# A change to a kernel

A Trainium2 kernel in Tile. Each change is traced through the code before it is run; then its result is given, and at the end why.

## The inputs

From the reference program:

~~~python
D_MODEL = 2048
BATCH = 1
SEQ = 512
DEPTH = 1
ATTN_WIDTH = D_MODEL // 2
ATTN_HEAD_DIM = 128
ATTN_HEADS = ATTN_WIDTH // ATTN_HEAD_DIM
DILATED_BRANCHES = ((128, 1), (512, 4), (2048, 16))
ROPE_THETA = 500000.0
ROPE_DIM = ATTN_HEAD_DIM // 4
HG_WIDTH = D_MODEL - ATTN_WIDTH
HG_EXPAND = 128
HG_HEADS = HG_WIDTH // HG_EXPAND
HG_CHUNK = 64
MIX_WIDTH = ATTN_WIDTH + HG_WIDTH
IN_COLS = 3 * ATTN_WIDTH + 4 * HG_WIDTH
D_FF = 4 * D_MODEL
N_MOD = 6
EPS = 1e-6
kernel_name = 'hybrid_dilated_attn_hgrn2_block'
_drawn_inputs = setup_inputs
def setup_inputs(seed: int = 0) -> dict:
    key = jax.random.key(seed)
    ks = jax.random.split(key, 20)
    f32 = jnp.float32
    nrm = lambda k, shape, scale: jax.random.normal(k, shape, f32) * scale
    gain = lambda k, shape: 1.0 + 0.05 * jax.random.normal(k, shape, f32)
    x = jax.random.normal(ks[0], (BATCH, SEQ, D_MODEL), f32)
    c = jax.random.normal(ks[1], (BATCH, D_MODEL), f32)
    positions = (jnp.arange(SEQ, dtype=jnp.int32)[None, :]
                 + jax.random.randint(ks[2], (BATCH, 1), 0, 4096, dtype=jnp.int32))
    return {
        'x': x,
        'c': c,
        'positions': positions,
        'norm1_w': gain(ks[3], (DEPTH, D_MODEL)),
        'w_ada': nrm(ks[4], (DEPTH, D_MODEL, N_MOD * D_MODEL), 0.5 * D_MODEL ** -0.5),
        'b_ada': nrm(ks[5], (DEPTH, N_MOD * D_MODEL), 0.02),
        'w_in': nrm(ks[6], (DEPTH, D_MODEL, IN_COLS), D_MODEL ** -0.5),
        'q_norm_w': gain(ks[7], (DEPTH, ATTN_HEAD_DIM)),
        'k_norm_w': gain(ks[8], (DEPTH, ATTN_HEAD_DIM)),
        'attn_out_norm_w': gain(ks[9], (DEPTH, ATTN_WIDTH)),
        'hg_lb_logits': nrm(ks[10], (DEPTH + 1, HG_WIDTH), 0.5),
        'hg_norm_w': gain(ks[11], (DEPTH, HG_EXPAND)),
        'w_out': nrm(ks[12], (DEPTH, MIX_WIDTH, D_MODEL), MIX_WIDTH ** -0.5),
        'norm2_w': gain(ks[13], (DEPTH, D_MODEL)),
        'w_ff1': nrm(ks[14], (DEPTH, D_MODEL, D_FF), D_MODEL ** -0.5),
        'w_ff2': nrm(ks[15], (DEPTH, D_FF, D_MODEL), D_FF ** -0.5),
    }
def setup_inputs(seed=0):
    import zlib
    import numpy as np
    out = dict(_drawn_inputs(seed))
    spreads = {}
    factors = {'norm1_w': 4.863,
     'q_norm_w': 8.0,
     'k_norm_w': 8.0,
     'attn_out_norm_w': 31.162,
     'hg_lb_logits': 7.483,
     'hg_norm_w': 7.366,
     'norm2_w': 8.0}
    for name, (base, spread) in spreads.items():
        noise = np.random.default_rng([zlib.crc32(name.encode()), seed]).standard_normal(out[name].shape)
        drawn = base * np.exp(spread * noise) if base else spread * noise
        out[name] = __import__('jax').numpy.asarray(drawn.astype(out[name].dtype))
    for name, factor in factors.items():
        out[name] = (out[name] * factor).astype(out[name].dtype)
    return out
~~~

## The kernel

This version passes the check below. Parts that the changes do not touch are left out, as marked.

~~~python
from contextlib import ExitStack
import concourse.bass as bass
import concourse.tile as tile
from concourse import mybir
from concourse._compat import with_exitstack
from concourse.masks import make_identity
F32 = mybir.dt.float32
F32R = mybir.dt.float32r
I32 = mybir.dt.int32
AF = mybir.ActivationFunctionType
ALU = mybir.AluOpType
AX = mybir.AxisListType
P = 128
D = 2048
S = 512
NK = D // P
NT = S // P
AH = 8
HH = 8
DH = 128
FF = 4 * D
EPS = 1e-6
MAGIC = 12582912.0
# ... lines 24 to 27 left out
NLEV = 6
QS = float(DH) ** -0.5
def _split(nc, pool, src, n=512, eng=None):
    hi = pool.tile([P, 512], F32R, name="whi", tag="whi")[:, 0:n]
    lo = pool.tile([P, 512], F32R, name="wlo", tag="wlo")[:, 0:n]
    nc.scalar.copy(hi, src)
    (eng or nc.vector).tensor_tensor(lo, src, hi.bitcast(F32), op=ALU.subtract)
    return hi, lo
@with_exitstack
def hybrid_block(ctx, tc, x, c, positions, norm1_w, w_ada, b_ada, w_in, q_norm_w, k_norm_w,
                 attn_out_norm_w, hg_lb_logits, hg_norm_w, w_out, norm2_w, w_ff1, w_ff2,
                 lnc, hgmask, inv_freq, out):
    nc = tc.nc
    pe, dve, act, pool = nc.tensor, nc.vector, nc.scalar, nc.gpsimd
    x_t = x[0].rearrange("(t p) d -> p t d", p=P)
    o_t = out[0].rearrange("(t p) d -> p t d", p=P)
# ... lines 44 to 48 left out
    const = ctx.enter_context(tc.tile_pool(name="const", bufs=1))
    pw = ctx.enter_context(ExitStack())
    wr = pw.enter_context(tc.tile_pool(name="wr", bufs=4))
    pa = ctx.enter_context(ExitStack())
    ca = pa.enter_context(tc.tile_pool(name="ca", bufs=1))
    dr = ctx.enter_context(tc.tile_pool(name="dr", bufs=1, space=bass.MemoryType.DRAM))
    ps = ctx.enter_context(tc.tile_pool(name="ps", bufs=4, space=bass.MemoryType.PSUM))
    def bank(name, tag="bg"):
        return ps.tile([P, 512], F32, name=name, tag=tag)
    ident = const.tile([P, P], F32, name="ident")
    make_identity(nc, ident)
    mhalf = const.tile([P, 32], F32, name="mhalf")
    pool.memset(mhalf, -0.5)
    crow = ca.tile([P, P], F32, name="crow", tag="rows")
    nc.sync.dma_start(crow[0:NK], c[0].rearrange("(r p) -> r p", p=P))
    nc.sync.dma_start(crow[NK:2 * NK], norm1_w[0].rearrange("(r p) -> r p", p=P))
    nc.sync.dma_start(crow[2 * NK:P], b_ada[0].rearrange("(r p) -> r p", p=P))
    ps_c = bank("ps_c")
    pe.transpose(ps_c[:, 0:P], crow, ident)
    n1c = const.tile([P, NK], F32, name="n1c")
    dve.tensor_copy(n1c, ps_c[:, NK:2 * NK])
    bcol = const.tile([P, 96], F32, name="bcol")
    dve.tensor_copy(bcol, ps_c[:, 2 * NK:P])
    sc = const.tile([P, NK], F32, name="sc")
    sig_ready = act.activation(sc, ps_c[:, 0:NK], AF.Sigmoid)
    sc_ready = dve.tensor_tensor(sc, ps_c[:, 0:NK], sc, op=ALU.mult)
    rows = ca.tile([P, P], F32, name="rows", tag="rows")
    pool.memset(rows, 0.0)
    posi = ca.tile([NT, P], I32, name="posi")
    pool.dma_start(rows[0:16], norm2_w[0].rearrange("(r p) -> r p", p=P))
    pool.dma_start(rows[16:24], attn_out_norm_w[0].rearrange("(r p) -> r p", p=P))
    pool.dma_start(rows[24:40], hg_lb_logits.rearrange("l (r p) -> (l r) p", p=P))
    pool.dma_start(rows[40:41], hg_norm_w)
    pool.dma_start(posi, positions[0].rearrange("(r p) -> r p", p=P))
    cols = const.tile([P, 48], F32, name="cols")
    n2c, aoc, hgc, posc = cols[:, 0:16], cols[:, 16:24], cols[:, 40:41], cols[:, 44:48]
    rw = ca.tile([P, 2, 32], F32, name="rw")
    wcol = ca.tile([P, 2], F32, name="wcol")
    for i, w in enumerate((q_norm_w, k_norm_w)):
        pool.dma_start(rw[:, i], w[:, 0:32].broadcast_to([P, 32]))
        pool.dma_start(wcol[:, i:i + 1], w.rearrange("o p -> p o"))
    pool.memset(wcol[0:32], 1.0)
    lnc_sb = ca.tile([P, 512], F32, name="lnc_sb")
    pool.dma_start(lnc_sb, lnc)
    hgm = ca.tile([P, NLEV, 32], F32, name="hgm")
    pool.dma_start(hgm, hgmask.rearrange("p (l t) -> p l t", t=32))
    ifq = ca.tile([P, 16], F32, name="ifq")
    pool.dma_start(ifq, inv_freq.broadcast_to([P, 16]))
    def gemv(view, vec, col0, n=512, early=False):
        accs = [(work("acc") if early else gv.tile([P, 512], F32, name="acc"))[:, 0:n] for _ in range(2)]
        nk = 512 // n
        for k0 in range(0, NK, nk):
            raw = spare.pop(0) if early and spare else slot("araw") if early else gv.tile([P, 512], F32, name="araw", bufs=4)
            raw = raw.rearrange("p (k n) -> p k n", n=n)
            nc.sync.dma_start(raw, view[:, k0:k0 + nk, col0:col0 + n])
            for k in range(k0, k0 + nk):
                acc = accs[k % 2]
                if k < 2:
                    dve.tensor_scalar(acc, raw[:, k - k0], vec[:, k:k + 1], None, op0=ALU.mult)
                else:
                    dve.scalar_tensor_tensor(acc, raw[:, k - k0], vec[:, k:k + 1], acc, op0=ALU.mult, op1=ALU.add)
            yield
        gemv.acc = accs
    def run_all(g):
        for _ in g:
            pass
        return gemv.acc
    def to_cols(accs, dst):
        nb = accs[0].shape[1] // P
        parts = 1 if nb == 4 else 2
        if parts == 1:
            dve.tensor_tensor(accs[0], accs[0], accs[1], op=ALU.add)
        yield
        pc = bank("pc")
        for j in range(nb):
            for u in range(parts):
                c = (j * parts + u) * P
                pe.transpose(pc[:, c:c + P], accs[u][:, j * P:(j + 1) * P], ident)
        for j in range(nb):
            c = pc[:, j * parts * P:(j + 1) * parts * P]
            act.activation(c, c, AF.Copy, accum_out=dst[:, j:j + 1])
    g1c = const.tile([P, NK], F32, name="g1c")
    s1c = const.tile([P, NK], F32, name="s1c")
    g2c = const.tile([P, NK], F32, name="g2c")
    s2c = const.tile([P, NK], F32, name="s2c")
    gcol = const.tile([P, NK], F32, name="gcol")
    def mod_cols(kind, b, dst, nw, n=512, early=False):
        for _ in gemv(ada_v, sc, kind * D + b * n, n, early):
            yield
        nb = n // P
        d = dst[:, b * nb:(b + 1) * nb]
        yield from to_cols(gemv.acc, d)
        dve.tensor_tensor(d, d, bcol[:, kind * NK + b * nb:kind * NK + (b + 1) * nb], op=ALU.add)
        if nw is not None:
            mod_cols.last = dve.scalar_tensor_tensor(d, d, 1.0, nw[:, b * nb:(b + 1) * nb], op0=ALU.add, op1=ALU.mult)
        yield
    def mod_rows(kind, dst):
        col = gcol
        for b in range(4):
            yield from mod_cols(kind, b, col, None)
        for _ in range(3):
            yield
        pr = bank("pr")
        pe.transpose(pr[0:NK, 0:P], col, ident)
        row = work("row")
        act.copy(row[0:NK, 0:P], pr[0:NK, 0:P])
        nc.sync.dma_start(dst.rearrange("o (r p) -> (o r) p", p=P), row[0:NK, 0:P])
        yield
    def load_w(view, k0, c0, n=512, eng=None, ahead=True, raws=None):
        with tc.high_priority() if ahead else ExitStack():
            raw = wr.tile([P, 2, n], F32, name="wraw", tag="raw", bufs=4)
            nc.sync.dma_start(raw, view[:, k0:k0 + 2, c0:c0 + n])
            if raws is not None:
                raws[:] = [raw[:, 0], raw[:, 1]]
            return [_split(nc, wr, raw[:, j], n, eng if j else None) for j in range(2)]
    def tok_mm(banks, hi, lo, whi, wlo, first, last):
        for ti in range(NT):
            ts = slice(ti * P, (ti + 1) * P)
            pe.matmul(banks[ti], lhsT=hi[:, ts], rhs=whi, start=first, stop=False)
            pe.matmul(banks[ti], lhsT=hi[:, ts], rhs=wlo, start=False, stop=False)
            pe.matmul(banks[ti], lhsT=lo[:, ts], rhs=whi, start=False, stop=last)
    def ch_mm(banks, hi, lo, whi, wlo, first, last):
        for j in range(len(banks)):
            js = slice(j * P, (j + 1) * P)
            pe.matmul(banks[j], lhsT=whi[:, js], rhs=hi, start=first, stop=False)
            pe.matmul(banks[j], lhsT=whi[:, js], rhs=lo, start=False, stop=False)
            pe.matmul(banks[j], lhsT=wlo[:, js], rhs=hi, start=False, stop=last)
    def rstd_of(dst, ss, n, inv_n):
        dve.tensor_scalar(dst, ss, inv_n, EPS, op0=ALU.mult, op1=ALU.add)
        pool.tensor_tensor(dst, dst, mhalf[:, 0:n], op=ALU.pow)
    io = pa.enter_context(tc.tile_pool(name="io", bufs=30))
    pk = ctx.enter_context(ExitStack())
    gv = pk.enter_context(tc.tile_pool(name="gv", bufs=2))
    wk = pk.enter_context(tc.tile_pool(name="wk", bufs=8))
    atp = pk.enter_context(tc.tile_pool(name="atp", bufs=1))
    sm = pk.enter_context(tc.tile_pool(name="sm", bufs=4))
    edge = ctx.enter_context(tc.tile_pool(name="edge", bufs=1, side="right"))
    edge.tile([P, 24], F32, name="edge_pad")
    ph1 = ctx.enter_context(ExitStack())
    ph0 = ctx.enter_context(ExitStack())
    hp1 = ph1.enter_context(tc.tile_pool(name="hp1", bufs=1, side="right"))
    hp0 = ph0.enter_context(tc.tile_pool(name="hp0", bufs=1, side="right"))
    def slot(name, dt=F32):
        return io.tile([P, 512], dt, name=name, tag="io")
    def work(name, dt=F32):
        return wk.tile([P, 512], dt, name=name, tag="wk")
    def pair(i):
        return [(hp0, hp1)[i % 2].tile([P, S], F32R, name=f"{c}{i}", tag=f"{c}{i}") for c in ("hi", "lo")]
    def split_to(hl, src):
        act.copy(hl[0], src)
        dve.tensor_tensor(hl[1], src, hl[0].bitcast(F32), op=ALU.subtract)
    for i in (*range(0, NK, 2), *range(1, NK, 2)):
        pair(i)
    hhi, hlo, spare = [], [], []
    first_scale = mod_cols(1, 0, g1c, n1c, 256, True)
    for _ in range(8):
        next(first_scale)
    xs = [[slot("xs") for _ in range(4)] for _ in range(NT)]
    ssx = sm.tile([P, NT, 4], F32, name="ssx", bufs=1)
    rx = sm.tile([P, NT], F32, name="rx", bufs=1)
# ... lines 209 to 211 left out
    for q in range(4):
        for ti in range(NT):
            jk = work("jk")
            with tc.issue_after(sc_ready.ins), tc.issue_after(sig_ready.ins):
                if q == 3 and ti % 2:
                    dve.tensor_tensor_reduce(jk, xs[ti][q], xs[ti][q], op0=ALU.mult, op1=ALU.add, scale=1.0, scalar=0.0,
                                             accum_out=ssx[:, ti, q:q + 1])
                else:
                    act.activation(jk, xs[ti][q], AF.Square, accum_out=ssx[:, ti, q:q + 1])
    dve.tensor_reduce(rx, ssx, axis=AX.X, op=ALU.add)
    rstd_of(rx, rx, NT, 1.0 / D)
    run_all(first_scale)
    second_scale = mod_cols(1, 1, g1c, n1c, 256, True)
    spare.extend((hp0, hp1)[k % 2].tile([P, 512], F32, name="araw", tag=f"{c}{k}")
                 for k in range(8, NK) for c in ("hi", "lo"))
    for _ in range(8):
        next(second_scale)
    xnT = []
    for q in range(4):
# ... lines 231 to 235 left out
        for j in range(4):
            pt = bank("ptx")
            for ti in range(NT):
                pe.transpose(pt[:, ti * P:(ti + 1) * P], xs[ti][q][:, j * P:(j + 1) * P], ident)
            t = slot("xnT")
            act.copy(t, pt)
            xnT.append(t)
    def first_groups(c_f, c_q, before, after):
        bt = [bank("prj", tag="mm") for _ in range(4)]
        bc = [bank("prc") for _ in range(2)]
        for k0 in range(0, NK, 2):
            before(k0)
            wt = load_w(win_v, k0, c_f, ahead=False)
            wc = load_w(win_v, k0, c_q, 256, None, ahead=False)
            for j in range(2):
                k = k0 + j
# ... lines 252 to 255 left out
    def scale_block(k0):
        if k0 == 0:
            run_all(second_scale)
        elif k0 < 14:
            run_all(mod_cols(1, k0 // 2 + 1, g1c, n1c, 256, True))
        for k in (k0, k0 + 1):
            scaled(k)
    def shift_start(k0):
        if k0 == 14:
            for _ in range(12):
                bg_step()
    shift_done, behind = set(), []
    def shift_gen(b):
        yield from mod_cols(0, b, s1c, None, 512, True)
        shift_done.add(b)
    def shift_block(k0):
        behind.extend((k0, k0 + 1))
        for _ in range(8):
            bg_step()
        while k0 == NK - 2 and len(shift_done) < 4:
            bg_step()
        for k in [k for k in behind if k // 4 in shift_done]:
            shifted(k)
            behind.remove(k)
    def scaled(k):
        for l, t in zip((hhi, hlo), pair(k)):
            l.append(t)
        act.activation(xnT[k], xnT[k], AF.Copy, scale=g1c[:, k:k + 1])
        act.copy(hhi[k], xnT[k])
        dve.tensor_tensor(hlo[k], xnT[k], hhi[k].bitcast(F32), op=ALU.subtract)
    def shifted(k):
        act.activation(hhi[k], xnT[k], AF.Identity, bias=s1c[:, k:k + 1])
        act.activation(xnT[k], xnT[k], AF.Identity, bias=s1c[:, k:k + 1])
        dve.tensor_tensor(hlo[k], xnT[k], hhi[k].bitcast(F32), op=ALU.subtract)
    bgw = []
    def bg_step():
        while bgw:
            try:
                return next(bgw[0])
            except StopIteration:
                bgw.pop(0)
    tasks = []
    def tick(n=1):
        for _ in range(n):
            while tasks:
                try:
                    next(tasks[0])
                    break
                except StopIteration:
                    tasks.pop(0)
    owed = [0.0]
    def project(c0, mm, rate=1.85, after=None):
        banks = [bank("prj", tag="mm") for _ in range(4)]
        for k0 in range(0, NK, 2):
            for j, (whi, wlo) in enumerate(load_w(win_v, k0, c0, 512, None)):
                k = k0 + j
                mm(banks, hhi[k], hlo[k], whi, wlo, k == 0, k == NK - 1)
                tick()
                owed[0] += rate
# ... lines 315 to 323 left out
    def split_mix():
        if len(mixp) == NK or mix[korder[len(mixp)]] is None:
            return False
        mixp.append(pair(len(mixp)))
        split_to(mixp[-1], mix[korder[len(mixp) - 1]])
        return True
    def split_early(k):
        if k >= 8 and len(mixp) < k - 1:
            split_mix()
    def evac(banks, name):
        ts = []
        for ti in range(NT):
            t = slot(name)
            with tc.high_priority():
                act.copy(t, banks[ti])
            ts.append(t)
        return ts
    def qk_norm(ts, i, rs):
        for ti in range(NT):
            jk = wk.tile([P, 512], F32, name="jk", tag="ev", bufs=2)
            for h in range(4):
                hs = slice(h * DH, (h + 1) * DH)
                act.activation(jk[:, hs], ts[ti][:, hs], AF.Square, accum_out=rs[:, ti, h:h + 1])
            tv = ts[ti].rearrange("p (h d) -> p h d", d=DH)
            x1, x2 = tv[:, :, 0:16], tv[:, :, 16:32]
            r = sm.tile([P, 4, 4, 16], F32, name="rot", bufs=2)
# ... lines 350 to 365 left out
    def qk(c0, name, i):
        ts = evac(project(c0, tok_mm), name)
        rs = sm.tile([P, NT, 4], F32, name=f"rs{i}", bufs=2)
        bgw.insert(0, qk_norm(ts, i, rs))
        return ts if i else (ts, rs)
    def attention(qr, ks, vs):
        qs, rsq = qr
        place = {3: (0, 0), 2: (1, 0), 0: (1, 384), 1: (2, 0)}
        def heads_t(h):
            tT = []
            for i, src in enumerate((qs, ks)):
                pt = bank("ptq")
                for ti in range(NT):
                    pe.transpose(pt[:, ti * P:(ti + 1) * P], src[ti][:, h * DH:(h + 1) * DH], ident)
                t = work("qT")
                act.activation(t, pt, AF.Copy, scale=wcol[:, i:i + 1])
                tT.append(t)
            return tT
        def scores(h, qT, kT):
            lsum = sm.tile([P, NT], F32, name="lsum")
            m = sm.tile([P, NT], F32, name="m")
# ... lines 387 to 416 left out
        def values(h, p_sb, lsum):
            hs = slice(h * DH, (h + 1) * DH)
            po = bank("po")
            for ti in range(NT):
                b, o = place[ti]
                for sj in range(ti + 1):
                    pe.matmul(po[:, ti * P:(ti + 1) * P], lhsT=p_sb[b][:, o + sj * P:o + (sj + 1) * P],
                              rhs=vs[sj][:, hs], start=sj == 0, stop=sj == ti)
            dve.reciprocal(lsum, lsum)
            for ti in range(NT):
                dve.tensor_scalar(qs[ti][:, hs], po[:, ti * P:(ti + 1) * P], lsum[:, ti:ti + 1], None, op0=ALU.mult)
# ... lines 428 to 442 left out
    def attention_out(aos):
        ssa = sm.tile([P, NT, 2], F32, name="ssa", bufs=1)
        ra = sm.tile([P, NT], F32, name="ra", bufs=1)
        for ti in range(NT):
            for u in range(2):
                jk = wk.tile([P, 512], F32, name="jk", tag="ev", bufs=2)
# ... lines 449 to 459 left out
    def to_mix(k, src, hs, wcol):
        pt = bank("ptm")
        for ti in range(NT):
            pe.transpose(pt[:, ti * P:(ti + 1) * P], src[ti][:, hs], ident)
        mix[k] = slot("mix")
        act.activation(mix[k], pt, AF.Identity, scale=wcol)
    at_bufs = []
    def forget(hd, src, f, bias=0.0):
        act.activation(f, src, AF.Sigmoid, bias=bias)
        dve.tensor_scalar(f, f, omlb[:, hd:hd + 1], lb[:, hd:hd + 1], op0=ALU.mult, op1=ALU.add)
    def hgrn_q(ht):
# ... lines 471 to 477 left out
        for q in qs:
            sg = wk.tile([P, 512], F32, name="sg", tag="ev", bufs=2)
# ... lines 480 to 482 left out
        return qs
    def blocks32(dst, lhs, rhs):
        for b in range(16):
            r0 = (b % 4) * 32
            bs = slice(b * 32, b * 32 + 32)
            pe.matmul(dst[r0:r0 + 32, (b // 4) * 32:(b // 4) * 32 + 32], lhsT=lhs[:, bs], rhs=rhs[:, bs],
                      start=True, stop=True)
    def hgrn_head(h, f, q, vs, ss):
        hs = slice(h * DH, (h + 1) * DH)
        AT = at_bufs[h % 2]
        far_sb = atp.tile([P, 6, P], F32, name="far_sb")
# ... lines 494 to 496 left out
        near = sm.tile([P, 4, 32], F32, name="near", bufs=2)
        def level(L):
            with tc.high_priority(offset=400):
                return level_ops(L)
# ... lines 501 to 517 left out
        def masked(src, l0, nl):
            mt = work("mt")[:, 0:nl * P].rearrange("p (l b t) -> p l b t", l=nl, t=32)
            for l in range(nl):
                dve.tensor_tensor(mt[:, l], src[:, l], hgm[:, l0 + l:l0 + l + 1].broadcast_to([P, 4, 32]), op=ALU.mult)
            if nl == 4:
                dve.tensor_tensor(mt[:, 0:2], mt[:, 0:2], mt[:, 2:4], op=ALU.add)
            return mt
# ... lines 525 to 580 left out
        for i, at in enumerate(((0, 1), (2, 3), (0, 2), (0, 3), (1, 2), (1, 3))):
# ... lines 582 to 592 left out
    def hgrn(fs, qs, vs, rs):
        ss = sm.tile([P, 4, NT], F32, name="hss", bufs=2)
        for h in range(4):
            yield from hgrn_head(h, fs[h], qs[h], vs, ss)
        rstd_of(rs.rearrange("p t h -> p (t h)"), ss.rearrange("p t h -> p (t h)"), 16, 1.0 / DH)
    def hg_gate(ht):
# ... lines 599 to 605 left out
        for g in gs:
            sg = wk.tile([P, 512], F32, name="sg", tag="ev", bufs=2)
# ... lines 608 to 610 left out
        return gs
    def hg_out(ht, gs, os_, rs):
        for _ in range(3):
            yield
        for h in range(4):
            hs = slice(h * DH, (h + 1) * DH)
            for ti in range(NT):
                dve.scalar_tensor_tensor(gs[ti][:, hs], os_[h][:, ti * P:(ti + 1) * P], rs[:, h, ti:ti + 1],
                                         gs[ti][:, hs], op0=ALU.mult, op1=ALU.mult)
            yield
            to_mix(8 + ht * 4 + h, gs, hs, hgc)
# ... lines 622 to 624 left out
    gate1 = dr.tile([1, D], F32, name="gate1")
    gate2 = dr.tile([1, D], F32, name="gate2")
# ... lines 627 to 630 left out
    for i in range(2):
        at = ca.tile([P, 4, P], F32, name=f"AT{i}")
        pool.memset(at, 0.0)
        at_bufs.append(at)
    def keep(banks, name, scale=1.0):
        ts = []
        for b in banks:
            t = slot(name)
            act.activation(t, b, AF.Copy, scale=scale)
            ts.append(t)
        return ts
    def shift_through(col0):
        yield from gemv(win_v, s1c, col0, early=col0 < 4096 + 512)
        col = sm.tile([P, 8], F32, name="scol", bufs=2)
        yield from to_cols(gemv.acc, col[:, 0:4])
        for h in range(4):
            if col0 == 3072:
                dve.tensor_scalar(col[:, 4 + h:5 + h], col[:, h:h + 1], QS, None, op0=ALU.mult)
                sg = wk.tile([P, 512], F32, name="sg", tag="ev", bufs=2)
                act.activation(sg, hq0[h], AF.Sigmoid, scale=1.0 / QS, bias=col[:, h:h + 1])
                dve.scalar_tensor_tensor(hq0[h], hq0[h], col[:, 4 + h:5 + h], sg, op0=ALU.add, op1=ALU.mult)
            else:
# ... lines 653 to 659 left out
    with tc.issue_after(mod_cols.last.ins):
        posf = ca.tile([NT, P], F32, name="posf")
        dve.tensor_copy(posf, posi)
        ps_v = bank("ps_v")
        pe.transpose(ps_v[:, 0:P], rows, ident)
        pe.transpose(ps_v[:, P:P + NT], posf, ident[0:NT, 0:NT])
        dve.tensor_copy(cols[:, 0:41], ps_v[:, 0:41])
        dve.tensor_copy(posc, ps_v[:, P:P + NT])
        lbm = ca.tile([P, 8], F32, name="lbm")
        lbe = ca.tile([P, 16], F32, name="lbe")
        lb = ca.tile([P, 8], F32, name="lb")
        omlb = ca.tile([P, 8], F32, name="omlb")
# ... lines 672 to 680 left out
        rot_w = ca.tile([P, 2, 4, NT, 16], F32, name="rot_w")
# ... lines 682 to 709 left out
        for i in range(2):
            for j, (tab, h) in enumerate(((cosT, 0), (sinT, 1), (cosT, 1), (sinT, 0))):
                w = rw[:, i:i + 1, h * 16:(h + 1) * 16].broadcast_to([P, NT, 16])
                pool.tensor_tensor(rot_w[:, i, j], tab, w, op=ALU.mult)
    bt, bc = first_groups(4096 + 512, 3072 + 256, lambda k0: None, shift_block)
    f1 = keep(bt, "f")
    hq0 += keep(bc, "gq", QS)
    later.insert(0, shift_through(4096 + 512))
    ordered = ctx.enter_context(ExitStack())
    ordered.enter_context(tc.manual_schedule(engines={mybir.EngineType.PE}))
    hrs = [sm.tile([P, 4, NT], F32, name=f"hrs{i}", bufs=1) for i in range(2)]
# ... lines 721 to 743 left out
    def project_out(q, rate, after):
        banks = [bank("prj", tag="bg" if q % 2 and i < 2 else "mm") for i in range(4)]
        for i0 in range(0, NK, 2):
            for j, (whi, wlo) in enumerate(load_w(wout_v, korder[i0], q * 512)):
                i = i0 + j
                while q == 0 and len(mixp) <= i:
# ... lines 750 to 761 left out
    def nothing(i):
        pass
    banks = project_out(0, 0, nothing)
# ... lines 765 to 768 left out
    up = pw.enter_context(tc.tile_pool(name="up", bufs=1))
    xr = pw.enter_context(tc.tile_pool(name="xr", bufs=4))
    up_ = ctx.enter_context(ExitStack())
    gp = up_.enter_context(tc.tile_pool(name="gp", bufs=1))
    x1p = up_.enter_context(tc.tile_pool(name="x1p", bufs=1))
    gv = up_.enter_context(tc.tile_pool(name="gv2", bufs=2))
    wk = gv
    gate1_bc = gp.tile([P, D], F32, name="gate1_bc", tag="gate")
# ... lines 777 to 780 left out
    x1 = [[x1p.tile([P, 512], F32, name=f"x1_{ti}_{q}") for q in range(4)] for ti in range(NT)]
    x1d = dr.tile([S, D], F32, name="x1d").rearrange("(t p) d -> p t d", p=P)
    ss2 = const.tile([P, NT, 4], F32, name="ss2")
    r2 = const.tile([P, NT], F32, name="r2")
    uT = [up.tile([P, S], F32, name=f"u{k}") for k in range(NK)]
    h2 = [None] * NK
    def x1_transposed(q, tag):
        yield
        yield
        for j in range(4):
            k = q * 4 + j
            pt = bank("pt2", tag=tag)
            for ti in range(NT):
                pe.transpose(pt[:, ti * P:(ti + 1) * P], x1[ti][q][:, j * P:(j + 1) * P], ident)
            act.activation(uT[k], pt, AF.Copy, scale=g2c[:, k:k + 1])
            yield
    def u_split(k):
        if k < 12:
            h2[k] = pair(k)
            split_to(h2[k], uT[k])
    def residual(q, banks):
        qs_ = slice(q * 512, (q + 1) * 512)
        with tc.high_priority():
            for ti in (2, 3, 0, 1) if q % 2 else range(NT):
                act.copy(x1[ti][q], banks[ti])
        for ti in range(NT):
            t = x1[ti][q]
            dve.tensor_tensor(t, t, gate1_bc[:, qs_], op=ALU.mult)
            dve.tensor_tensor(t, t, xin[ti], op=ALU.add)
            act.activation(xin[ti], t, AF.Square, accum_out=ss2[:, ti, q:q + 1])
            pool.dma_start(x1d[:, ti, qs_], t)
    for q in range(4):
        xin = []
        for ti in range(NT):
            t = xr.tile([P, 512], F32, name="xin", tag="x")
# ... lines 816 to 819 left out
        residual(q, banks)
        tasks.append(x1_transposed(q, "bg" if q < 3 else "mm"))
    while bgw:
        bg_step()
    dve.tensor_reduce(r2, ss2, axis=AX.X, op=ALU.add)
    rstd_of(r2, r2, NT, 1.0 / D)
    def first_hidden():
        banks = [bank("f1") for _ in range(4)]
        accs = [gv.tile([P, 512], F32, name="acc") for _ in range(2)]
        rbc = gv.tile([P, 512], F32, name="rbc", bufs=1)
        raws = []
        for k0 in range(0, NK, 2):
            for j, (whi, wlo) in enumerate(load_w(ff1_v, k0, 0, 512, None, raws=raws)):
                k = k0 + j
                if k >= 12:
# ... lines 835 to 837 left out
                if k < 2:
                    dve.tensor_scalar(accs[k], raws[j], s2c[:, k:k + 1], None, op0=ALU.mult)
                else:
                    dve.scalar_tensor_tensor(accs[k % 2], raws[j], s2c[:, k:k + 1], accs[k % 2], op0=ALU.mult, op1=ALU.add)
                if 2 <= k < 8:
                    tick()
                if k == 8:
                    pr = bank("prow", tag="mm")
                    for ti in range(NT):
                        pe.transpose(pr[:, ti * P:(ti + 1) * P], r2[:, ti:ti + 1].broadcast_to([P, P]), ident)
                    act.copy(rbc, pr)
                if k >= 8:
                    for i in range((k - 8) * 2, (k - 8) * 2 + 2):
                        if i <= k:
                            h2_finish(i, rbc)
        bias = sm2
        run_all(to_cols(accs, bias))
        for j in range(4):
            r = xr.tile([P, 512], F32, name="relu", tag="x")
            dve.tensor_tensor(r, banks[j], rbc, op=ALU.mult)
            act.activation(r, r, AF.Relu, bias=bias[:, j:j + 1])
            yield r
    def h2_finish(k, rbc):
        dve.tensor_tensor(uT[k], uT[k], rbc, op=ALU.mult)
        act.activation(h2[k][0], uT[k], AF.Identity, bias=s2c[:, k:k + 1])
        act.activation(uT[k], uT[k], AF.Identity, bias=s2c[:, k:k + 1])
        dve.tensor_tensor(h2[k][1], uT[k], h2[k][0].bitcast(F32), op=ALU.subtract)
    def hidden(g):
        banks = [bank("f1", tag="mm" if g % 2 else "bg") for _ in range(4)]
        for k0 in range(0, NK, 2):
            for j, (whi, wlo) in enumerate(load_w(ff1_v, k0, g * 512)):
                k = k0 + j
                ch_mm(banks, *h2[k], whi, wlo, k == 0, k == NK - 1)
                if 2 <= k < 14:
                    tick()
        for j in range(4):
            r = xr.tile([P, 512], F32, name="relu", tag="x")
            act.activation(r, banks[j], AF.Relu)
            yield r
    NG = FF // 512
    FORMS = 7
    PLAIN = 4
    KG = 4
    def forms_in_dram(name, n, forms=FORMS):
        return [dr.tile([n * forms * P, 512], F32, name=f"{name}_{c}d").rearrange("(g i p) n -> g i p n", i=forms, p=P)
                for c in ("hi", "lo")]
    fparts, hparts = forms_in_dram("f", NG), forms_in_dram("h", KG, 8)
    def split_out(fs, a, b, stage, in_place, dst):
        hi = stage()[:, 0:b - a]
        lo = fs[:, a:b].bitcast(F32R) if in_place else stage()[:, 0:b - a]
        act.copy(hi, fs[:, a:b])
        dve.tensor_tensor(lo, fs[:, a:b], hi.bitcast(F32), op=ALU.subtract)
        for d, t in zip(dst, (hi, lo)):
            pool.dma_start(d.rearrange("i p n -> p i n"), t.rearrange("p i a t -> p i (a t)").bitcast(F32))
    def make_forms(fs, dst, g, stage, in_place=False):
        a21, a11, a22, a12, s1, s2, s4 = (fs[:, i] for i in range(FORMS))
        dve.tensor_tensor(s1, a21, a22, op=ALU.add)
        dve.tensor_tensor(a21, a11, a21, op=ALU.subtract)
        dve.tensor_tensor(s2, s1, a11, op=ALU.subtract)
        dve.tensor_tensor(s4, a12, s2, op=ALU.subtract)
        yield
        for a, b in ((0, 2), (2, 4), (4, 6), (6, 7)):
            split_out(fs, a, b, stage, in_place, [d[g, a:b] for d in dst])
            yield
    def block(fs, j):
        return fs[:, j % 2 * 2:j % 2 * 2 + 2, j // 2]
    def halves(t):
        return t.rearrange("p (s t) -> p s t", t=256)
    def plain_forms():
        return stg.tile([P, FORMS, 2, 256], F32, name="fs", bufs=1)
    def plain_stage():
        return stg.tile([P, 2, 2, 256], F32R, name="part", bufs=5)
    def input_forms(u):
        xf = stg.tile([P, 4, 2, 256], F32, name="xf", bufs=1)
        s1, s2, s4, s3 = (xf[:, i] for i in range(4))
        for a in range(2):
            ev, od = (halves(uT[4 * u + 2 * a + e]) for e in range(2))
            a21, a11, a22, a12 = ev[:, 0], ev[:, 1], od[:, 0], od[:, 1]
            dve.tensor_tensor(s1[:, a], a21, a22, op=ALU.add)
            dve.tensor_tensor(s3[:, a], a11, a21, op=ALU.subtract)
            dve.tensor_tensor(s2[:, a], s1[:, a], a11, op=ALU.subtract)
            dve.tensor_tensor(s4[:, a], a12, s2[:, a], op=ALU.subtract)
            for d, t in zip(hparts, h2[4 * u + 2 * a]):
                pool.dma_start(d[u, 1, :, a * 256:(a + 1) * 256], t[:, 256:512].bitcast(F32))
        yield
        for a in (0, 2):
            split_out(xf, a, a + 2, plain_stage, False, [d[u, 4 + a:6 + a] for d in hparts])
            yield
    sm2 = const.tile([P, 4], F32, name="f1bias")
    st_ = ctx.enter_context(ExitStack())
    for g in range(PLAIN):
        rs = list(hidden(g) if g else first_hidden())
        if g == 0:
            up_.close()
            stg = st_.enter_context(tc.tile_pool(name="stg", bufs=1, reuse_waits="tile"))
        fs = plain_forms()
        for j, r in enumerate(rs):
            dve.tensor_tensor(block(fs, j), halves(r), halves(r), op=ALU.mult)
        for _ in make_forms(fs, fparts, g, plain_stage):
            pass
        if g == 0:
            tasks.extend(input_forms(u) for u in range(KG))
    while tasks:
        tick()
    st_.close()
    pw.close()
    ph0.close()
    s_ = {}
    pools = {}
    for n, b in (("raw12", 4), ("spl3", 1), ("s15", 1), ("raw22", 4), ("spl1", 1), ("spl2", 1), ("s67", 1), ("raw21", 4),
                 ("fs2", 1), ("stA", 3), ("raw11", 4), ("spl0", 1), ("stB", 1), ("fp", 4)):
        pools[n] = ctx.enter_context(tc.tile_pool(name=n, bufs=b, reuse_waits="tile"))
        if n[0:2] in ("s1", "s6"):
            for i in n[1:3]:
                for t in range(2):
                    s_[int(i), t] = pools[n].tile([P, 512], F32, name=f"s{i}{t}")
# ... lines 954 to 957 left out
    NC = NG // KG
    def operand(src, c, i):
        if src is hparts and i in (4, 2):
            half = slice(256, 512) if i == 2 else slice(0, 256)
            return [[[h2[4 * u + 2 * a + 1][j][:, half] for a in range(2)] for u in range(KG)] for j in range(2)]
        out_ = [[], []]
        for h in range(0, KG, 2):
            for o, d, n in zip(out_, src, "hl"):
                t = pools["fp"].tile([P, 2, 2, 256], F32R, name=f"F{n}")
                g = KG * c + h
                slot_ = (hslot_of if src is hparts else slot_of)[i]
                pool.dma_start(t.rearrange("p g a t -> p g (a t)").bitcast(F32),
                               d[g:g + 2, slot_].rearrange("g p n -> p g n"))
                o.extend([t[:, u, a] for a in range(2)] for u in range(2))
        return out_
    def weights(view, g0, c0, order):
        w = {}
        second = ((1, 1), (0, 1)) if order[1] == 3 else ((0, 1), (1, 1))
        with tc.high_priority():
            for e, n in ((0, 0), *second, (1, 0)):
                for u in range(KG):
                    w[u, e, n] = raw = pools[f"raw{e + 1}{n + 1}"].tile([P, 2, 512], F32, name="raw2")
                    nc.sync.dma_start(raw, view[:, g0 + u, e, :, c0 + n * 512:c0 + (n + 1) * 512])
        return w
    split_done, cast_done = [], []
    def sum_of(dst, a, b, first):
        with tc.issue_after(split_done[7].ins) if first else ExitStack():
            dve.tensor_tensor(dst, a, b, op=ALU.subtract)
    def part(i, u, w, first):
        b11, b12, b21, b22 = (w[u, e, n] for e in range(2) for n in range(2))
        if i == 5:
            sum_of(b11, b12, b11, first)
        if i == 6:
            sum_of(b11, b22, b11, first)
# ... lines 992 to 996 left out
        hi = pools[f"spl{u}"].tile([P, 2, 512], F32R, name="vhi")
        lo = pools[f"spl{u}"].tile([P, 2, 512], F32R, name="vlo")
        cast_done.append(act.copy(hi, src))
        split_done.append(dve.tensor_tensor(lo, src, hi.bitcast(F32), op=ALU.subtract))
        return hi, lo
    def product(i, src, c, w, tag, by_tile, first, early):
        banks = [bank("f2", tag=tag) for _ in range(2)]
        fh, fl = operand(src, c, i)
        def mm(u, whi, wlo, ts_):
            for a in range(2):
                for t in ts_:
                    ts = slice(t * P, (t + 1) * P)
                    first, end = u + a == 0, u + a == KG
                    pe.matmul(banks[t], lhsT=fh[u][a][:, ts], rhs=whi[:, a], start=first, stop=False)
                    pe.matmul(banks[t], lhsT=fh[u][a][:, ts], rhs=wlo[:, a], start=False, stop=False)
                    pe.matmul(banks[t], lhsT=fl[u][a][:, ts], rhs=whi[:, a], start=False, stop=end)
        if by_tile:
            ws = [part(i, u, w, first) for u in range(KG)]
            for t in range(2):
                for u in range(KG):
                    mm(u, *ws[u], (t,))
        else:
            for u in range(KG):
                with tc.high_priority() if early else ExitStack():
                    ws = part(i, u, w, first)
                mm(u, *ws, range(2))
                if u == KG - 1 or src is hparts:
                    tick()
        return banks
    staged = [0]
    def stage():
        staged[0] += 1
        return pools["stB" if staged[0] % 4 == 0 else "stA"].tile([P, 2, 2, 256], F32R, name="part2")
    def turn(b, n, cs):
        fs = pools["fs2"].tile([P, FORMS, 2, 256], F32, name="fs2")
        for j in (0, 2, 1, 3):
            pt = bank("pt3")
            for ti in range(NT):
                pe.transpose(pt[:, ti * P:(ti + 1) * P], cs[((5, 7), (6, 1))[ti // 2][1 - n]][ti % 2][:, j * P:(j + 1) * P],
                             ident)
            act.activation(block(fs, j), halves(pt), AF.Relu)
            if j >= 2:
                v = fs[:, (j - 2) * 2:(j - 2) * 2 + 2]
                act.activation(v, v, AF.Square)
        yield
        yield from make_forms(fs, fparts, 2 * b + n, stage, True)
    def combine(i, t, b, cs, third):
        s1, s5, s6, s7 = (cs[j][t] for j in (1, 5, 6, 7))
        if i in (1, 5):
            act.copy(cs[i][t], b)
        if i == 6:
            dve.tensor_tensor(s6, s1, b, op=ALU.add)
        if i == 7:
            dve.tensor_tensor(s7, s6, b, op=ALU.add)
            dve.tensor_tensor(s6, s6, s5, op=ALU.add)
            dve.tensor_tensor(s5, s5, s7, op=ALU.add)
            if third:
                dve.tensor_tensor(s6, s6, third[t], op=ALU.add)
        if i == 3 and not third:
            dve.tensor_tensor(s6, s6, b, op=ALU.add)
        if i == 4:
            dve.tensor_tensor(s7, s7, b, op=ALU.subtract)
        if i == 2:
            dve.tensor_tensor(s1, s1, b, op=ALU.add)
    def turned(*a):
        tasks.append(turn(*a))
        while len(tasks) > 1:
            tick()
        tick()
    def after(cs):
        return {1: cs[5], 5: cs[6], 6: cs[1], 7: cs[7]}
    cs = {i: [s_[i, t] for t in range(2)] for i in (1, 5, 6, 7)}
    for b in range(PLAIN // 2, NG // 2):
        first = b == PLAIN // 2
        w = weights(ff1_s, 0, b * 1024, first_order if first else order)
        third = None
        if not first:
            before, cs = cs, after(cs)
        for j, i in enumerate(first_order if first else order):
            banks = product(i, hparts, 0, w, "bg" if first and j < 2 else "mm", False, first, first and j < 2)
            if first and i == 3:
                third = banks
# ... lines 1079 to 1088 left out
    late = ctx.enter_context(tc.tile_pool(name="late", bufs=1, side="right", reuse_waits="tile"))
    accs7 = {(i, t): late.tile([P, 512], F32, name=f"a{i}{t}") for i in (3, 4, 2) for t in range(2)}
# ... lines 1091 to 1093 left out
    sums = {(r, n, t): late.tile([P, 512], F32, name=f"d{r}{n}{t}") for r in range(2) for n in range(2) for t in range(2)}
    gates = []
    def gated(y, q, r, n, t):
        d = sums[r, n, t]
        dve.tensor_tensor(y, y, gates[q][:, n], op=ALU.mult)
        dve.tensor_tensor(d, d, y, op=ALU.add)
    def place(q, r, n, t):
        return slice(2 - 2 * r + t, 3 - 2 * r + t), slice(q * 1024 + n * 512, q * 1024 + (n + 1) * 512)
    def residual_in(q):
        if not gates:
            t = pools["fs2"].tile([P, FORMS, 2, 256], F32, name="gate2", tag="fs2")
            gates.extend(t[:, 2 * i:2 * i + 2].rearrange("p i a t -> p i (a t)") for i in range(2))
        act.dma_start(gates[q], gate2[:, q * 1024:(q + 1) * 1024].rearrange("o (n c) -> o n c", n=2)
                      .broadcast_to([P, 2, 512]))
        for (r, n, t), d in sums.items():
            ti, cs = place(q, r, n, t)
            act.dma_start(d, x1d[:, ti, cs].rearrange("p o n -> p (o n)"))
    def store(q, r, n, t):
        ti, cs = place(q, r, n, t)
        nc.sync.dma_start(o_t[:, ti, cs].rearrange("p o n -> p (o n)"), sums[r, n, t])
    def finish(q, i, t, b):
        A = {j: accs7[j, t] for j in order}
        if i != 2:
            dve.tensor_tensor(A[i], A[i], b, op=ALU.add)
        if i == 1:
            dve.tensor_tensor(A[2], A[2], A[1], op=ALU.add)
            gated(A[2], q, 0, 0, t)
        if i == 6:
            dve.tensor_tensor(A[6], A[6], A[1], op=ALU.add)
        if i == 7:
            dve.tensor_tensor(A[7], A[7], A[6], op=ALU.add)
            dve.tensor_tensor(A[6], A[6], A[5], op=ALU.add)
            dve.tensor_tensor(A[5], A[5], A[7], op=ALU.add)
            gated(A[5], q, 1, 1, t)
            store(q, 1, 1, t)
        if i == 3:
            dve.tensor_tensor(A[3], A[3], A[6], op=ALU.add)
            gated(A[3], q, 0, 1, t)
            store(q, 0, 1, t)
        if i == 4:
            dve.tensor_tensor(A[4], A[7], A[4], op=ALU.subtract)
            gated(A[4], q, 1, 0, t)
            store(q, 1, 0, t)
        if i == 2:
            dve.tensor_tensor(A[1], b, gates[q][:, 0], op=ALU.mult)
            dve.tensor_tensor(sums[0, 0, t], sums[0, 0, t], A[1], op=ALU.add)
            store(q, 0, 0, t)
    for q in range(2):
        for c in range(NC):
            w = weights(ff2_s, c * KG, q * 1024, order)
            for j, i in enumerate(order):
                banks = product(i, fparts, c, w, "mm", i == 2 and c == NC - 1, False, False)
                if q + c == 0 and i == 5:
                    turned(NG // 2 - 1, 0, cs)
                for t in range(2):
                    if c == 0:
                        act.copy(accs7[i, t], banks[t])
                    elif c < NC - 1:
                        dve.tensor_tensor(accs7[i, t], accs7[i, t], banks[t], op=ALU.add)
                    else:
                        finish(q, i, t, banks[t])
            if c == 1:
                with tc.issue_after(cast_done[-1].ins):
                    residual_in(q)
    ordered.close()
_INS = ['x', 'c', 'positions', 'norm1_w', 'w_ada', 'b_ada', 'w_in', 'q_norm_w', 'k_norm_w', 'attn_out_norm_w',
        'hg_lb_logits', 'hg_norm_w', 'w_out', 'norm2_w', 'w_ff1', 'w_ff2']
_OUTS = [((1, S, D), 'float32')]
def _constants():
    import numpy as np
    t = np.arange(P)[:, None]
# ... lines 1165 to 1180 left out
    return {"lnc": lnc, "hgmask": np.tile(m, (4, 1)), "inv_freq": inv}
def _program(arrays):
    import concourse.bacc as bacc
    nc = bacc.Bacc("TRN2", target_bir_lowering=False, num_devices=1)
    args = [nc.dram_tensor(n, a.shape, mybir.dt.from_np(a.dtype), kind="ExternalInput").ap()
            for n, a in arrays.items()]
    args.append(nc.dram_tensor("out_0_dram", _OUTS[0][0], F32, kind="ExternalOutput").ap())
    with tile.TileContext(nc, schedule_with_timeline_sim=True) as tc:
        hybrid_block(tc, *args)
    return nc
def kernel(**inputs):
    import numpy as np
    from concourse.bass_utils import run_bass_kernel_spmd
    arrays = {f"in_{n}_dram": np.ascontiguousarray(inputs[n]) for n in _INS}
    arrays.update({f"in_{n}_dram": np.ascontiguousarray(a) for n, a in _constants().items()})
    nc = _program(arrays)
    r = run_bass_kernel_spmd(nc, [arrays], core_ids=[0])
    return r.results[0]["out_0_dram"]
~~~

## The check

Each version is built for the chip and then run in the instruction-level simulator with its race detector on. The run must end, and the outputs must be finite and agree with the reference within bounds. A version can fail by a data race, a semaphore race, a deadlock, NaN or inf, wrong values, a read of memory that it has not written, or a refusal by the build. The simulator fills memory that was never written with NaN and refuses most reads of bytes that still belong to an earlier tile. Tile gives a tile its slot at its first write; tiles of one tag take their slots in the order in which the code first writes them, while other ready work may be reordered; a deadlock over slots is found when the kernel is built.

## Change 1, to the kernel above

~~~diff
--- before.py
+++ after.py
@@ -113,13 +113,13 @@
         for _ in g:
             pass
         return gemv.acc
-    def to_cols(accs, dst):
+    def to_cols(accs, dst, tag="bg"):
         nb = accs[0].shape[1] // P
         parts = 1 if nb == 4 else 2
         if parts == 1:
             dve.tensor_tensor(accs[0], accs[0], accs[1], op=ALU.add)
         yield
-        pc = bank("pc")
+        pc = bank("pc", tag=tag)
         for j in range(nb):
             for u in range(parts):
                 c = (j * parts + u) * P
@@ -851,12 +851,10 @@
                         if i <= k:
                             h2_finish(i, rbc)
         bias = sm2
-        run_all(to_cols(accs, bias))
+        run_all(to_cols(accs, bias, "mm"))
         for j in range(4):
-            r = xr.tile([P, 512], F32, name="relu", tag="x")
-            dve.tensor_tensor(r, banks[j], rbc, op=ALU.mult)
-            act.activation(r, r, AF.Relu, bias=bias[:, j:j + 1])
-            yield r
+            dve.tensor_tensor(banks[j], banks[j], rbc, op=ALU.mult)
+            yield banks[j], bias[:, j:j + 1]
     def h2_finish(k, rbc):
         dve.tensor_tensor(uT[k], uT[k], rbc, op=ALU.mult)
         act.activation(h2[k][0], uT[k], AF.Identity, bias=s2c[:, k:k + 1])
@@ -871,9 +869,7 @@
                 if 2 <= k < 14:
                     tick()
         for j in range(4):
-            r = xr.tile([P, 512], F32, name="relu", tag="x")
-            act.activation(r, banks[j], AF.Relu)
-            yield r
+            yield banks[j], 0.0
     NG = FF // 512
     FORMS = 7
     PLAIN = 4
@@ -882,14 +878,15 @@
         return [dr.tile([n * forms * P, 512], F32, name=f"{name}_{c}d").rearrange("(g i p) n -> g i p n", i=forms, p=P)
                 for c in ("hi", "lo")]
     fparts, hparts = forms_in_dram("f", NG), forms_in_dram("h", KG, 8)
-    def split_out(fs, a, b, stage, in_place, dst):
+    def split_out(fs, a, b, stage, in_place, dst, behind=None):
         hi = stage()[:, 0:b - a]
         lo = fs[:, a:b].bitcast(F32R) if in_place else stage()[:, 0:b - a]
         act.copy(hi, fs[:, a:b])
         dve.tensor_tensor(lo, fs[:, a:b], hi.bitcast(F32), op=ALU.subtract)
-        for d, t in zip(dst, (hi, lo)):
-            pool.dma_start(d.rearrange("i p n -> p i n"), t.rearrange("p i a t -> p i (a t)").bitcast(F32))
-    def make_forms(fs, dst, g, stage, in_place=False):
+        with tc.issue_after(behind[-1].ins) if behind else ExitStack():
+            for d, t in zip(dst, (hi, lo)):
+                pool.dma_start(d.rearrange("i p n -> p i n"), t.rearrange("p i a t -> p i (a t)").bitcast(F32))
+    def make_forms(fs, dst, g, stage, in_place=False, behind=None):
         a21, a11, a22, a12, s1, s2, s4 = (fs[:, i] for i in range(FORMS))
         dve.tensor_tensor(s1, a21, a22, op=ALU.add)
         dve.tensor_tensor(a21, a11, a21, op=ALU.subtract)
@@ -897,12 +894,18 @@
         dve.tensor_tensor(s4, a12, s2, op=ALU.subtract)
         yield
         for a, b in ((0, 2), (2, 4), (4, 6), (6, 7)):
-            split_out(fs, a, b, stage, in_place, [d[g, a:b] for d in dst])
+            split_out(fs, a, b, stage, in_place, [d[g, a:b] for d in dst], behind)
             yield
     def block(fs, j):
         return fs[:, j % 2 * 2:j % 2 * 2 + 2, j // 2]
     def halves(t):
         return t.rearrange("p (s t) -> p s t", t=256)
+    def squared(fs, banks):
+        for j in (0, 2, 1, 3):
+            act.activation(block(fs, j), halves(banks[j][0]), AF.Relu, bias=banks[j][1])
+            if j in (2, 3):
+                v = fs[:, (j - 2) * 2:(j - 2) * 2 + 2]
+                act.activation(v, v, AF.Square)
     def plain_forms():
         return stg.tile([P, FORMS, 2, 256], F32, name="fs", bufs=1)
     def plain_stage():
@@ -931,8 +934,7 @@
             up_.close()
             stg = st_.enter_context(tc.tile_pool(name="stg", bufs=1, reuse_waits="tile"))
         fs = plain_forms()
-        for j, r in enumerate(rs):
-            dve.tensor_tensor(block(fs, j), halves(r), halves(r), op=ALU.mult)
+        squared(fs, rs)
         for _ in make_forms(fs, fparts, g, plain_stage):
             pass
         if g == 0:
@@ -966,8 +968,8 @@
                 t = pools["fp"].tile([P, 2, 2, 256], F32R, name=f"F{n}")
                 g = KG * c + h
                 slot_ = (hslot_of if src is hparts else slot_of)[i]
-                pool.dma_start(t.rearrange("p g a t -> p g (a t)").bitcast(F32),
-                               d[g:g + 2, slot_].rearrange("g p n -> p g n"))
+                loads.append(pool.dma_start(t.rearrange("p g a t -> p g (a t)").bitcast(F32),
+                                            d[g:g + 2, slot_].rearrange("g p n -> p g n")))
                 o.extend([t[:, u, a] for a in range(2)] for u in range(2))
         return out_
     def weights(view, g0, c0, order):
@@ -979,7 +981,7 @@
                     w[u, e, n] = raw = pools[f"raw{e + 1}{n + 1}"].tile([P, 2, 512], F32, name="raw2")
                     nc.sync.dma_start(raw, view[:, g0 + u, e, :, c0 + n * 512:c0 + (n + 1) * 512])
         return w
-    split_done, cast_done = [], []
+    split_done, cast_done, loads = [], [], []
     def sum_of(dst, a, b, first):
         with tc.issue_after(split_done[7].ins) if first else ExitStack():
             dve.tensor_tensor(dst, a, b, op=ALU.subtract)
@@ -1029,17 +1031,16 @@
         return pools["stB" if staged[0] % 4 == 0 else "stA"].tile([P, 2, 2, 256], F32R, name="part2")
     def turn(b, n, cs):
         fs = pools["fs2"].tile([P, FORMS, 2, 256], F32, name="fs2")
+        banks = [None] * 4
         for j in (0, 2, 1, 3):
             pt = bank("pt3")
             for ti in range(NT):
                 pe.transpose(pt[:, ti * P:(ti + 1) * P], cs[((5, 7), (6, 1))[ti // 2][1 - n]][ti % 2][:, j * P:(j + 1) * P],
                              ident)
-            act.activation(block(fs, j), halves(pt), AF.Relu)
-            if j >= 2:
-                v = fs[:, (j - 2) * 2:(j - 2) * 2 + 2]
-                act.activation(v, v, AF.Square)
-        yield
-        yield from make_forms(fs, fparts, 2 * b + n, stage, True)
+            banks[j] = pt, 0.0
+        squared(fs, banks)
+        yield
+        yield from make_forms(fs, fparts, 2 * b + n, stage, True, loads if 2 * b + n == NG - 2 else None)
     def combine(i, t, b, cs, third):
         s1, s5, s6, s7 = (cs[j][t] for j in (1, 5, 6, 7))
         if i in (1, 5):
@@ -1152,7 +1153,7 @@
                         dve.tensor_tensor(accs7[i, t], accs7[i, t], banks[t], op=ALU.add)
                     else:
                         finish(q, i, t, banks[t])
-            if c == 1:
+            if c == 1 - q:
                 with tc.issue_after(cast_done[-1].ins):
                     residual_in(q)
     ordered.close()
~~~

### Trace

**1. Hunks in order.**
- `to_cols` gains `tag="bg"`, which chooses the PSUM tag of `pc`.
- `first_hidden` passes "mm". It scales `banks[j]` in place on VectorE and yields (bank, bias column). The `relu` tiles of tag "x" go.
- `hidden` yields (bank, 0.0), and its ScalarE Relu into "x" goes.
- `split_out` and `make_forms` gain `behind`, which puts the two Pool stores under `tc.issue_after`.
- `squared` is new: Relu from four banks into `fs`, then two in-place Squares.
- The plain loop calls `squared(fs, rs)` in place of four DVE multiplies.
- `operand` appends each Pool load to `loads`, created beside `cast_done`.
- `turn` fills four `pt3` banks (tag bg) and then calls `squared`. It passes `loads` only for group 14.
- `residual_in(q)` moves from `c == 1` to `c == 1 - q`.

**2. Does `pc` in "mm" find a slot?** Pool `ps` has bufs=4 and two tags, so 8 banks. In `first_hidden` the four `f1` banks take all of bg. They now stay live until `squared`, which runs after `list(...)` returns. A `pc` in bg would need one of them, but it is in mm. The printed mm users before it are the projection banks, the four `pt2` of `x1_transposed(3, "mm")` and `prow`. Each `pt2` is read by `act.activation(uT[k], pt, ...)` and `prow` by `act.copy(rbc, pr)`, all traced before `pc`. The six ticks at k=2..7 cover that generator's two bare yields and its four j trips. Some lines of `first_hidden` are left out, but `h2_finish` needs `uT` complete in any case. `pc` is then read by four accumulating copies, so hidden(1) can take four mm slots. PE keeps trace order, and every slot that PE waits for is freed by earlier-traced work.

**3. Is the in-place multiply legal and ordered?** `dve.tensor_tensor(banks[j], banks[j], rbc, ...)` has one PSUM tensor input, one SBUF input and an fp32 PSUM output. The Trainium skill's PSUM page forbids two PSUM tensor inputs and narrow writes, and neither occurs. Both operands start at partition 0. The bank's last matmul (k=15, inside the partly unseen loop) is traced before it. Tile orders PE, DVE and ACT on the same tile, so no two engines meet in the bank.

**4. Does anything outlive `up_.close()`?** `rbc` and `accs` are in `gv2`, which closes there. `list(first_hidden())` exhausts the generator first, so all four reads of `rbc` and the transposes of `accs` are already traced. What travels on is `banks[j]` in `ps` and `bias = sm2` in `const`. `sm2` is assigned before the g loop, and its four columns are written by the `accum_out` copies. No carried reference points into a closed pool.

**5. `squared` by hand.** `block(fs, j)` is `fs[:, j % 2 * 2:j % 2 * 2 + 2, j // 2]`.
- j=0 writes forms 0:2, a=0.
- j=2 writes forms 0:2, a=1, and then squares `fs[:, 0:2]`, both halves written.
- j=1 writes forms 2:4, a=0.
- j=3 writes forms 2:4, a=1, and then squares `fs[:, 2:4]`.

Source `halves(bank)` is [P,2,256] and so is the block. Relu computes func(in + bias), so group 0 gives relu(bank·rbc + bias), as before. The others use 0.0. Every element is squared once. Slots 4..6 are written by `make_forms` as s1, s2, s4 before `split_out` reads them. The values match the removed form, with Square in place of a product; the skill lists square in the 1 ULP budget.

**6. Can holding the plain banks for `fs` close a circle?** `fs` has bufs=1. The banks are g=0 bg, g=1 mm, g=2 bg, g=3 mm. squared(1) waits for the last readers of fs(0): DVE sums, casts and subtractions, whose stage tiles are freed by Pool stores. None of these needs a PSUM bank or a later PE result. hidden(2) needs the bg banks that squared(0) reads, and hidden(3) the mm banks that squared(1) reads. At the next phase, products j<2 take 2+2 bg banks after squared(2), and later ones take mm after squared(3). The chain always runs backward in the trace.

**7. Four `pt3` at once.** Previously each was read before the next in the trace; now all four `pt3` are filled in the trace before the first read. bufs=4 is enough for that if no other bg holder is read later than the turn. The candidate is `third`, the banks of product 3 in the first block, possibly in bg. They are read in `combine` at i == 7. Turn n=1 reads cs[5] and cs[6], and n=0 reads cs[7] and cs[1]. The former are final only after i=7, the latter after 4 and 2. The lines calling `turned` in that loop are left out, yet valid operands require `third` to be consumed by then for n=1. In the printed call `turned(NG // 2 - 1, 0, cs)` all ff2 products use mm, so bg holds only older `pt3`, read by older `squared` calls.

**8. Are the transposes' sources overwritten early?** All sixteen transposes of a turn are still traced in the first tick, before the generator yields. Later writes to `cs`, including `act.copy(accs7[i, t], banks[t])` after the printed call, are traced after them, so Tile adds the write-after-read waits.

**9. `issue_after` with `loads`.** NG=16, so `behind` applies at 2b+n=14, that is b=7, n=0. The parameter shadows the outer list `behind`. `loads` is assigned before any call of `operand`, and by then it is filled. Each `split_out` takes the latest load traced, on Pool, the same queue as the stores. Could that load need the store? It was traced earlier. It waits for fp slots read by earlier products and for data of its own c; group 14 is read at c=3 (groups 12..15). Ticks for fparts come at `u == KG - 1`, after that product's last `mm`, so the fp readers are traced too. For a split in c=0 or c=1 the edge points backward. Is data order lost? The edge is NoSync and additional, and the DRAM dependency from store to the c=3 load remains. Stage tiles stA (3) and stB (1) only live longer.

**10. Is the task finished before c=3?** After its first tick the turn needs one for the sums and four for splits. Seven products at c=1 alone supply seven ticks, so the group 14 stores are traced before c=3's loads. The `gate2` tile in `fs2`, first written at the end of q=0, c=1, is likewise traced after the last `fs2` reader.

**11. `residual_in(1)` at c=0.** For q=0, c == 1 is unchanged. For q=1 it runs after the c=0 products. The `sums` it overwrites were last read by `store(0, ...)` in q=0, c=3, traced earlier, so the DMA waits for those stores. `gates[1]` is another slice of the tile, `t[:, 2:4]`, and `gates[0]` keeps its own. The results of c=0..2 of q=1 go only to `accs7`; `finish` at c=3 reads `sums` after the load. `cast_done[-1]` is an earlier ScalarE instruction on the issuing engine of `act.dma_start`, so that edge also points backward.

**12. Weighing.** No fault was found. The riskiest new access is the four-bank hold in bg, in `first_hidden` and in `turn`. It is closed by `run_all(to_cols(accs, bias, "mm"))` for the first and by the ff2 products' "mm" tag for the printed turn. What remains is the unseen calls of `turned` and the `.ins` of the Pool loads. A pass is expected.

Verdict before the run: it passes the check (chance of passing: 90 in 100).

### Result

The version passed the check. It also gave the right result on a Trainium2 chip.

## Why change 1 passed

A near version deadlocked:

~~~text
DeadlockException: Deadlock detected!
Tile pc_10990 (needed by I-10991, InstMatmult from kernel.py::126) is waiting for a slot of tag 'bg' of pool 'ps' (bufs=4); all of that tag's slots are held by f1_10584, f1_10585, f1_10586, f1_10587.
Tile whi_11137 (needed by I-11139, InstTensorCopy from kernel.py::33) is waiting for a slot of tag 'whi' (without tag= or offset=, a tile's tag is its name) of pool 'wr' (bufs=4); all of that tag's slots are held by whi_11050, whi_11054, whi_11084, whi_11088.
[cut]
~~~

From that version to this one:

~~~diff
--- before.py
+++ after.py
@@ -114,5 +114,5 @@
             pass
         return gemv.acc
-    def to_cols(accs, dst):
+    def to_cols(accs, dst, tag="bg"):
         nb = accs[0].shape[1] // P
         parts = 1 if nb == 4 else 2
@@ -120,5 +120,5 @@
             dve.tensor_tensor(accs[0], accs[0], accs[1], op=ALU.add)
         yield
-        pc = bank("pc")
+        pc = bank("pc", tag=tag)
         for j in range(nb):
             for u in range(parts):
@@ -852,5 +852,5 @@
                             h2_finish(i, rbc)
         bias = sm2
-        run_all(to_cols(accs, bias))
+        run_all(to_cols(accs, bias, "mm"))
         for j in range(4):
             dve.tensor_tensor(banks[j], banks[j], rbc, op=ALU.mult)
@@ -1154,5 +1154,5 @@
                     else:
                         finish(q, i, t, banks[t])
-            if c == 1:
+            if c == 1 - q:
                 with tc.issue_after(cast_done[-1].ins):
                     residual_in(q)
~~~

The place most likely to break is PSUM tag "bg" of pool `ps`, which has four slots. `first_hidden` opens `banks = [bank("f1") for _ in range(4)]`, and `bank` defaults to "bg", so those four tiles fill the tag. Before the change the fault could not arise from holding them past the generator. Now `yield banks[j], bias[:, j:j + 1]` hands the banks on, and their last reader is `squared(fs, rs)`, traced after `list(first_hidden())` ends. Each Relu there also needs the bias, and the bias comes from the `pc` tile of `to_cols`. If `pc` is in "bg", it needs a slot that is freed only by a reader that needs `pc`.

`run_all(to_cols(accs, bias, "mm"))` breaks that circle: the tags have separate slots, and the earlier "mm" tiles have readers traced before.

The near version has `pc = bank("pc")`. Its message says `pc_10990` waits for tag 'bg', all of it held by `f1_10584` to `f1_10587`, which is this circle. The `whi_11137` line is likely a consequence, the later weight splits backing up; the message is cut there. The `c == 1 - q` hunk does not touch PSUM slots. The slot rule comes from the message and the code.

The kernel before change 1, which also passed, kept `pc` in "bg".

The trace in hindsight. The forecast was right, and steps 2 and 12 decided it: `pc` in "mm" while the `f1` banks fill "bg". The trace did not say why the old kernel could keep `pc` in "bg": there `dve.tensor_tensor(r, banks[j], rbc, op=ALU.mult)` read the banks out without needing the bias.

Step 4 is false in "all four reads of `rbc`". The printed code has 20: four multiplies of `banks[j]`, and `h2_finish` for i = 0 to 15. All lie inside the generator, so its conclusion stands.

Step 7 rested on the left-out lines that call `turned`, step 2 partly on those of `first_hidden`. The result settles these doubts, and that `.ins` works on the Pool loads.

To carry over. When a change keeps PSUM banks alive until a later reader, check whether that reader's other operands need a new tile of the same tag. If the held banks fill all its slots, as four `f1` tiles fill "bg" here, and each is freed only by a reader that needs that tile, it cannot get a slot there; another tag, as here, cures that.
